# A change to a kernel

A Trainium2 kernel in raw Bass for eight cores. Each change is traced through the code before it is run; then its result is given, and at the end why.

## The inputs

From the reference program:

~~~python
D_MODEL = 2048
BATCH = 2
SEQ = 4096
DEPTH = 1
ROPE_THETA = 500000.0
EPS = 1e-6
A_GROUPS = 8
A_GROUP_DIM = 128
A_WIDTH = A_GROUPS * A_GROUP_DIM
CHUNK = 128
B_HEADS = 8
B_KV_HEADS = 2
B_HEAD_DIM = 128
B_WIDTH = B_HEADS * B_HEAD_DIM
IDX_HEADS = 16
IDX_DIM = 64
TOPK_MAX = 256
Q_BLOCK = 128
M_HEADS = 4
M_HEAD_DIM = 256
M_WIDTH = M_HEADS * M_HEAD_DIM
MEM_LEN = 256
SPLIT_SIZES = (
    A_WIDTH, A_WIDTH, A_WIDTH,
    B_WIDTH, B_KV_HEADS * B_HEAD_DIM, B_KV_HEADS * B_HEAD_DIM,
    B_WIDTH,
    IDX_HEADS * IDX_DIM, IDX_DIM, IDX_HEADS,
    M_WIDTH, M_WIDTH,
    D_MODEL, D_MODEL, D_MODEL,
)
D_IN = sum(SPLIT_SIZES)
SPLIT_OFFSETS = tuple(int(o) for o in np.cumsum(SPLIT_SIZES)[:-1])
def setup_inputs(seed: int = 0) -> dict:
    key = jax.random.key(seed)
    ks = jax.random.split(key, 24)
    f32 = jnp.float32
    nrm = lambda k, shape, scale: jax.random.normal(k, shape, f32) * scale
    L = DEPTH
    return {
        'x': jax.random.normal(ks[0], (BATCH, SEQ, D_MODEL), f32),
        'mem': jax.random.normal(ks[1], (BATCH, MEM_LEN, D_MODEL), f32),
        'positions': jnp.arange(SEQ, dtype=jnp.int32)[None, :]
                     + jax.random.randint(ks[2], (BATCH, 1), 0, 1024, dtype=jnp.int32),
        'norm_gain': 1.0 + nrm(ks[3], (L, D_MODEL), 0.01),
        'w_in': nrm(ks[4], (L, D_MODEL, D_IN), D_MODEL ** -0.5),
        'gmlp_ln_gain': 1.0 + nrm(ks[5], (L, A_WIDTH), 0.01),
        'gmlp_ln_bias': nrm(ks[6], (L, A_WIDTH), 0.01),
        'spatial_w': nrm(ks[7], (L, A_GROUPS, CHUNK, CHUNK), CHUNK ** -0.5),
        'spatial_b': 1.0 + nrm(ks[8], (L, A_GROUPS, CHUNK), 0.1),
        'w_branch_a': nrm(ks[9], (L, A_WIDTH, D_MODEL), A_WIDTH ** -0.5),
        'q_norm_gain': 1.0 + nrm(ks[10], (L, B_HEAD_DIM), 0.01),
        'k_norm_gain': 1.0 + nrm(ks[11], (L, B_HEAD_DIM), 0.01),
        'idx_k_ln_gain': 1.0 + nrm(ks[12], (L, IDX_DIM), 0.01),
        'idx_k_ln_bias': nrm(ks[13], (L, IDX_DIM), 0.01),
        'w_branch_b': nrm(ks[14], (L, B_WIDTH, D_MODEL), B_WIDTH ** -0.5),
        'mem_norm_gain': 1.0 + nrm(ks[15], (L, D_MODEL), 0.01),
        'w_mem_kv': nrm(ks[16], (L, D_MODEL, 2 * M_WIDTH), D_MODEL ** -0.5),
        'mem_q_norm_gain': 1.0 + nrm(ks[17], (L, M_HEAD_DIM), 0.01),
        'mem_k_norm_gain': 1.0 + nrm(ks[18], (L, M_HEAD_DIM), 0.01),
        'w_branch_m': nrm(ks[19], (L, M_WIDTH, D_MODEL), M_WIDTH ** -0.5),
        'w_out': nrm(ks[20], (L, D_MODEL, D_MODEL), D_MODEL ** -0.5),
    }
~~~

## The kernel

This version passes the check below. Parts that the changes do not touch are left out, as marked.

~~~python
import numpy as np
import concourse.bass as bass
import concourse.mybir as mybir
from concourse.bass_utils import run_bass_kernel_spmd
F32 = mybir.dt.float32
BF16 = mybir.dt.bfloat16
I32 = mybir.dt.int32
AF = mybir.ActivationFunctionType
ALU = mybir.AluOpType
AX = mybir.AxisListType
D = 2048
SEQ = 4096
# ... lines 13 to 32 left out
    def __init__(self, nc, name, table, counted, step=1):
# ... lines 34 to 36 left out
        self.step = step
        self.n = 0
    def mark(self, *event):
        self.n += self.step
        self.table[event] = self.n
        return self.sem
# ... lines 43 to 54 left out
        before, self.tenant[bank] = self.tenant[bank], drained
# ... lines 56 to 63 left out
    def tile(self, name, free, dtype):
        free = list(free)
        size = int(np.prod(free)) * (2 if dtype == BF16 else 4)
        off = self.top
        self.top += (size + 31) // 32 * 32
        assert self.top <= SBUF_HI, f"{name}: {self.top} > {SBUF_HI}"
        t = self.nc.alloc_sbuf_tensor_at(name, [128, int(np.prod(free))], dtype, offset=off)
        ap = t[:, :]
        if len(free) == 2:
            ap = ap.rearrange("p (a b) -> p a b", a=free[0], b=free[1])
        elif len(free) == 3:
            ap = ap.rearrange("p (a b c) -> p a b c", a=free[0], b=free[1], c=free[2])
        return ap
class Prog:
# ... lines 78 to 82 left out
        self.PE = self.counter("pe_done")
        self.ACT = self.counter("act_done")
        self.DVE = self.counter("dve_done")
        self.POOL = self.counter("pool_done")
        self.STAGE = self.counter("stage_done")
        self.CONST = self.counter("const_in", 16)
        self.GAIN = self.counter("gain_in", 16)
        self.X = [self.counter(f"x{i}_in", 16) for i in range(4)]
        self.POS = self.counter("pos_in", 16)
        self.WKV = self.counter("wkv_in", 16)
        self.W = [self.counter(f"w{i}_in", 16) for i in range(3)]
        self.WB = [self.counter(f"wb{i}_in", 16) for i in range(2)]
        self.CM = self.counter("mask_in", 16)
        self.LN = self.counter("gmlp_in", 16)
        self.XO = [self.counter(f"xo{i}_in", 16) for i in range(3)]
        self.Y = [self.counter(f"y{i}_out", 16) for i in range(3)]
        self.declare()
        self.plan()
    def counter(self, name, step=1):
        return Signal(self.nc, name, self.table.setdefault(name, {}), self.counted, step)
    def declare(self):
        def di(name, shape, dt=F32):
            return self.nc.dram_tensor(name, list(shape), dt, kind="ExternalInput").ap()
        self.xall = di("xall", [SEQ, D])
        self.xown = di("xown", [NOWN, D])
        self.pos_d = di("pos", [128, 32], I32)
        self.rows_d = di("rows", [128, NROWS])
        self.w_in = di("w_in", [D, D_IN])
        self.w_a = di("w_a", [1024, D])
        self.w_b = di("w_b", [1024, D])
        self.w_m = di("w_m", [1024, D])
        self.w_out = di("w_out", [D, D])
        self.w_mkv = di("w_mkv", [D, 2048])
        self.memx = di("memx", [256, D])
        self.gbc_d = di("gbc", [128, D])
        self.gmem_d = di("gmembc", [128, D])
        self.cols_d = di("cols", [128, NCOLS])
        self.lng_d = di("lng", [128, 1024])
        self.lnb_d = di("lnb", [128, 1024])
        self.wsT_d = di("wsT", [128, 8 * 128])
        self.sbt_d = di("sbt", [128, 8 * 128])
        self.cmneg_d = di("cmneg", [128, 512])
        self.pow2_d = di("pow2", [128, NIT + 2])
        self.y = self.nc.dram_tensor("y", [NOWN, D], F32, kind="ExternalOutput").ap()
    def plan(self):
        m = self.m = Mem(self.nc)
        self.psum = self.nc.alloc_psum_tensor("ps", [128, 8, 512], F32)
        self.ident = m.tile("ident", [128], BF16)
        self.ones = m.tile("ones", [128], BF16)
        self.cols = m.tile("cols", [NCOLS], F32)
        self.pow2 = m.tile("pow2", [NIT + 2], F32)
        row_top = m.top
        self.rows = m.tile("rows", [NROWS], F32)
        self.iwf = m.tile("iwf", [NB, 16], F32)
        self.cmnegb = m.tile("cmnegb", [512], BF16)
        self.bis = m.tile("bis", [16], F32)
        self.wtab = m.tile("wtab", [NIT + 2], F32)
        base = m.top
        self.kT = m.tile("kT", [2, SEQ], BF16)
        self.Vt = m.tile("Vt", [32, 256], BF16)
        self.ikT = m.tile("ikT", [SEQ], BF16)
        kvi_top = m.top
        self.hT = m.tile("hT", [16, NOWN], BF16)
        bt_top = m.top
        self.BT = m.tile("BT", [8, NOWN], BF16)
        wbase = m.top
        self.wbuf = [m.tile(f"w{i}", [16, 512], BF16) for i in range(2)]
        b1_top = m.top
        self.iqT = m.tile("iqT", [8, NOWN], BF16)
        self.qT = m.tile("qT", [8, NOWN], BF16)
        s_top = m.top
        self.Sb = [m.tile("S0", [SEQ], F32)]
        b1e_top = m.top
        self.diag = [m.tile(f"diag{i}", [16, 128], BF16) for i in range(2)]
        self.negmT = m.tile("negmT", [32, 128], BF16)
        self.Sb.append(m.tile("S1", [SEQ], F32))
        m.top = wbase
        self.relu = [m.tile(f"relu{i}", [512], BF16) for i in range(4)]
        self.Pb = [m.tile(f"P{i}", [512], BF16) for i in range(4)]
        self.negc = m.tile("negc", [1024], BF16)
        self.lmin = m.tile("lmin", [512], F32)
        self.rsum = [m.tile(f"rsum{i}", [512], F32) for i in range(2)]
        self.osb = [m.tile(f"osb{i}", [512], F32) for i in range(2)]
        self.junkb = m.tile("junkb", [SEQ], BF16)
        assert m.top <= b1_top
        m.top = b1_top
        self.x = [m.tile(f"x{i}", [D], F32) for i in range(4)]
        assert m.top == s_top
        m.top = bt_top
        self.hTt = [m.tile(f"hTt{i}", [16, 128], BF16) for i in range(3)]
        self.kn = [m.tile(f"kn{i}", [4, 256], BF16) for i in range(2)]
        assert m.top == wbase
        m.top = s_top
        xs_top = m.top
        self.xs = [m.tile(f"xs{i}", [D], BF16) for i in range(3)]
        self.gain = m.tile("gain", [D], F32)
        self.wkv = m.tile("wkv", [16, 592], BF16)
        self.cos24 = m.tile("cos24", [32, 24], F32)
        self.sin24 = m.tile("sin24", [32, 24], F32)
        self.rt = [m.tile(f"rt{i}", [128], F32) for i in range(4)]
        self.ikc = [m.tile(f"ikc{i}", [4, 64], F32) for i in range(2)]
        self.ikd = m.tile("ikd", [4, 128], BF16)
        self.xsm = [m.tile(f"xsm{i}", [8], F32) for i in range(4)]
        self.kss = [m.tile(f"kss{i}", [16], F32) for i in range(2)]
        self.qss = [m.tile(f"qss{i}", [16], F32) for i in range(2)]
        self.gqs = m.tile("gqs", [128], F32)
        self.qsq = m.tile("qsq", [128], F32)
        self.posi = m.tile("posi", [32], I32)
        self.posf = m.tile("posf", [32], F32)
        m.top = xs_top
        self.qn = [m.tile(f"qn{i}", [512], BF16) for i in range(4)]
        m.top = wbase
        self.identf = m.tile("identf", [128], F32)
        m.top = wbase + 16 * 512 * 2
        self.trig = [m.tile(f"trig{i}", [32, 24], F32) for i in range(5)]
        self.trig_i = self.trig[1].bitcast(I32)
        assert m.top <= b1_top
        m.top = b1_top
        self.MT = m.tile("MT", [8, NOWN], BF16)
        self.AT = m.tile("AT", [8, NOWN], BF16)
        self.zr = [m.tile(f"zr{i}", [512], BF16) for i in range(4)]
        b2_top = m.top
        self.mqT = m.tile("mqT", [8, NOWN], BF16)
        self.memT = m.tile("memT", [16, 256], BF16)
        self.kmT = m.tile("kmT", [8, 256], BF16)
        self.vm = m.tile("vm", [2, 1024], BF16)
        self.msq = [m.tile(f"msq{i}", [512], BF16) for i in range(4)]
        self.msd = [m.tile(f"msd{i}", [512], F32) for i in range(2)]
        self.mP = [m.tile(f"mP{i}", [512], BF16) for i in range(4)]
        self.gms = m.tile("gms", [8], F32)
        self.msm = [m.tile(f"msm{i}", [8], F32) for i in range(2)]
        m.top = b2_top
        self.mxs = [m.tile(f"mxs{i}", [D], BF16) for i in range(2)]
        m.top = b2_top
        self.vln = m.tile("vln", [NB, 1024], BF16)
        gv_top = m.top
        self.gv = m.tile("gv", [1024], F32)
        self.wsT = m.tile("wsT", [8, 128], BF16)
        self.vsm = [m.tile(f"vsm{i}", [16], F32) for i in range(4)]
        vt_top = m.top
        self.vt = [m.tile(f"vt{i}", [1024], F32) for i in range(3)]
        self.sgt = [m.tile(f"sgt{i}", [512], F32) for i in range(2)]
        self.wbr = [m.tile("wbr1", [8, 512], BF16)]
        m.top = b2_top
        self.accm = m.tile("accm", [4, NOWN], F32)
        m.top = gv_top
        self.sg = [m.tile(f"sg{i}", [512], F32) for i in range(2)]
        m.top = row_top
        self.sg.append(m.tile("sg2", [512], F32))
        m.top = vt_top
        self.xo = [m.tile(f"xo{i}", [512], F32) for i in range(3)]
        m.top = b2_top
        self.ot = [m.tile(f"ot{i}", [512], F32) for i in range(3)]
        m.top = base
        self.wbuf.append(m.tile("w2", [16, 512], BF16))
        b3_top = m.top
        self.mgain = m.tile("mgain", [D], F32)
        self.mx = [m.tile(f"mx{i}", [D], F32) for i in range(2)]
        m.top = b3_top
        self.wsf = m.tile("wsf", [8, 128], F32)
        self.sbt = m.tile("sbt", [8, 128], F32)
        self.lng = m.tile("lng", [1024], F32)
        self.lnb = m.tile("lnb", [1024], F32)
        self.wbr.insert(0, m.tile("wbr0", [8, 512], BF16))
        m.top = base
        self.mergedT = m.tile("mergedT", [16, NOWN], BF16)
        assert m.top <= kvi_top
# ... lines 250 to 259 left out
        b, before = self.banks.take(name, drained)
# ... lines 261 to 331 left out
        b, before = self.banks.take(("k", "ktr", g), (self.DVE, "k", "kT", g))
# ... lines 333 to 340 left out
        b, before = self.banks.take(("k", "itr", g), (self.ACT, "k", "ikT", g))
# ... lines 342 to 348 left out
    def act_sq(self, e, t):
# ... lines 350 to 352 left out
        e.activation(out=self.xs[t % 3], in_=self.x[t % 4], func=AF.Square, accum_out=self.xsm[t % 4][:, 0:1]).then_inc(self.ACT.mark("k", "sq", t), 1)
# ... lines 354 to 364 left out
    def act_keys(self, e, t):
# ... lines 366 to 372 left out
        for h in range(2):
            if t + h >= 1:
                e.wait_ge(*self.ACT.at("k", "ksq", *((t, 0) if h else (t - 1, 1))))
            e.activation(out=self.qsq, in_=ps[:, h * 128:(h + 1) * 128], func=AF.Square, scale=float(128 ** -0.5), accum_out=ks[:, 2 + h:3 + h]).then_inc(self.ACT.mark("k", "ksq", t, h), 1)
# ... lines 377 to 392 left out
        for which, tab in ((0, self.sin24), (1, self.cos24)):
# ... lines 394 to 411 left out
    def dve_trig(self, e):
# ... lines 413 to 417 left out
        e.tensor_tensor(out=ang, in0=self.posf.unsqueeze(2).to_broadcast([128, 32, 24]), in1=self.row(R_INV).unsqueeze(1).to_broadcast([128, 32, 24]), op=ALU.mult).then_inc(self.DVE.mark("k", "tg", 0), 1)
        e.wait_ge(*self.DVE.at("k", "tg", 0))
        for which in range(2):
            rr = self.trig[3 + which]
            if which == 1:
                e.tensor_scalar(out=ang, in0=ang, scalar1=PI / 2, scalar2=None, op0=ALU.add).then_inc(self.DVE.mark("k", "tg", 1), 1)
# ... lines 424 to 428 left out
            e.scalar_tensor_tensor(out=rr, in0=kf, scalar=-2 * PI, in1=ang, op0=ALU.mult, op1=ALU.add).then_inc(self.DVE.mark("k", "tg", 6 + which), 1)
# ... lines 430 to 488 left out
    def pool_rope(self, e, ev, x1, x2, cos, sin, tmp, before):
# ... lines 490 to 498 left out
        e.tensor_tensor(out=x2, in0=c, in1=d, op=ALU.add).then_inc(self.POOL.mark(*ev), 1)
    def pool_kv(self, e):
        e.wait_ge(*self.ACT.at("k", "trig", 1))
        e.wait_ge(*self.CONST.at("all"))
        for g in range(8):
# ... lines 504 to 506 left out
            e.tensor_tensor(out=ikc, in0=ikc, in1=self.row(R_GIK).unsqueeze(1).to_broadcast([128, 4, 64]), op=ALU.mult).then_inc(self.POOL.mark("k", "ikg", g), 1)
            e.wait_ge(*self.POOL.at("k", "ikg", g))
            e.tensor_tensor(out=ikc, in0=ikc, in1=self.row(R_BIK).unsqueeze(1).to_broadcast([128, 4, 64]), op=ALU.add).then_inc(self.POOL.mark("k", "ikb", g), 1)
            kn = self.kn[g % 2].rearrange("p t (h d) -> p t h d", h=2)
            cosk = self.cos24[:, ts, 0:16].unsqueeze(2).to_broadcast([128, 4, 2, 16])
            sink = self.sin24[:, ts, 0:16].unsqueeze(2).to_broadcast([128, 4, 2, 16])
# ... lines 513 to 519 left out
            e.tensor_copy(out=self.ikd.rearrange("p t (y d) -> p t y d", y=2), in_=ikc.unsqueeze(2).to_broadcast([128, 4, 2, 64])).then_inc(self.POOL.mark("k", "ikd", g), 1)
# ... lines 521 to 540 left out
        b, before = self.banks.take(("q", "tr", u), (self.DVE, "q", "T", u) if u < 16 else (self.ACT, "q", "T", u))
# ... lines 542 to 548 left out
    def act_q(self, e):
        for u in range(34):
            if u < 32:
# ... lines 552 to 558 left out
                else:
# ... lines 560 to 562 left out
                    for h in range(4):
# ... lines 564 to 567 left out
                        e.activation(out=self.qsq, in_=ps[:, h * 128:(h + 1) * 128], func=AF.Square, scale=float(128 ** -0.5), accum_out=ss[:, h:h + 1]).then_inc(self.ACT.mark("q", "sq", u, h), 1)
# ... lines 569 to 600 left out
    def pool_q(self, e):
        e.dma_start(out=self.cmnegb, in_=self.cmneg_d).then_inc(self.CM.mark("all"), 16)
        for u in range(32):
# ... lines 604 to 613 left out
            cos = self.cos24[:, 4 * i, f0:f0 + hd].unsqueeze(1).to_broadcast([128, nh, hd])
            sin = self.sin24[:, 4 * i, f0:f0 + hd].unsqueeze(1).to_broadcast([128, nh, hd])
# ... lines 616 to 654 left out
            while na < len(a) or nb < len(b):
                if nb == len(b) or (na < len(a) and na * len(b) <= nb * len(a)):
                    order.append(a[na])
                    na += 1
                else:
                    order.append(b[nb])
                    nb += 1
        return order
    def pe_prod(self, e, i, n):
        c, h = self.idx_steps(i)[n]
        p, sub = h // 2, h % 2
        half = slice(sub * 64, (sub + 1) * 64)
        b, before = self.banks.take(("prod", i, n), (self.ACT, "relu", i, n), n % 2)
        if before:
            e.wait_ge(*before[0].at(*before[1:]))
        e.matmul(self.bank(b), lhsT=self.iqT[half, p, i * 128:(i + 1) * 128], rhs=self.ikT[half, c * 512:(c + 1) * 512], start=True, stop=True).then_inc(self.PE.mark("prod", i, n), 1)
    def pe_idx(self, e, i, n):
        steps = self.idx_steps(i)
        c, h = steps[n]
        last = c == i
        if h == 0:
            b, before = self.banks.take(("score", i, c), (self.ACT, "S", i, c), (2, 7)[c % 2])
            if before:
                e.wait_ge(*before[0].at(*before[1:]))
        b = self.bank(self.banks.of(("score", i, c)))
        e.wait_ge(*self.ACT.at("relu", i, n))
        e.matmul(b, lhsT=self.diag[i % 2][:, h, :], rhs=self.relu[n % 4], start=(h == 0), stop=(h == 15 and not last)).then_inc(self.PE.mark("wsum", i, n), 1)
        if h == 15 and last:
            e.wait_ge(*self.CM.at("all"))
            e.matmul(b, lhsT=self.ident, rhs=self.cmnegb, start=False, stop=True).then_inc(self.PE.mark("masked", i), 1)
        if n + 2 < len(steps):
            self.pe_prod(e, i, n + 2)
    def act_relu(self, e, i, n):
        e.wait_ge(*self.PE.at("prod", i, n))
        back = self.idx_back(i, n, 4)
        if back:
            e.wait_ge(*self.PE.at("wsum", *back))
        e.activation(out=self.relu[n % 4], in_=self.bank(self.banks.of(("prod", i, n))), func=AF.Relu).then_inc(self.ACT.mark("relu", i, n), 1)
    def act_score(self, e, i, c):
        if i >= 2:
            e.wait_ge(*self.DVE.at("negc", i - 2, (4 * (i - 1) + 7) // 8 - 1))
        e.wait_ge(*(self.PE.at("masked", i) if c == i else self.PE.at("wsum", i, 16 * c + 15)))
        e.activation(out=self.Sb[i % 2][:, c * 512:(c + 1) * 512], in_=self.bank(self.banks.of(("score", i, c))), func=AF.Copy).then_inc(self.ACT.mark("S", i, c), 1)
    def pool_diag(self, e, i):
        if i >= 2:
            e.wait_ge(*self.PE.at("masked", i - 2))
        e.tensor_tensor(out=self.diag[i % 2], in0=self.ident.unsqueeze(1).to_broadcast([128, 16, 128]), in1=self.iwf[:, i, :].unsqueeze(2).to_broadcast([128, 16, 128]), op=ALU.mult).then_inc(self.POOL.mark("diag", i), 1)
    def dve_bis(self, e, i):
        S, nk = self.Sb[i % 2], 512 * (i + 1)
        Sv = S[:, 0:nk]
        hi0, lo0, mid, cnt, tmp, thr = (self.bis[:, j:j + 1] for j in range(6))
        DVE = self.DVE
        e.wait_ge(*self.ACT.at("S", i, i))
        e.tensor_reduce(out=hi0, in_=Sv, axis=AX.X, op=ALU.max).then_inc(DVE.mark("hi", i), 1)
        ls = slice(i * 512, (i + 1) * 512)
        e.tensor_scalar(out=self.lmin, in0=S[:, ls], scalar1=-1.0e29, scalar2=2.0e30, op0=ALU.is_lt, op1=ALU.mult).then_inc(DVE.mark("lm", i), 1)
        e.wait_ge(*DVE.at("lm", i))
        e.tensor_tensor(out=self.lmin, in0=self.lmin, in1=S[:, ls], op=ALU.add).then_inc(DVE.mark("lm2", i), 1)
        e.wait_ge(*DVE.at("lm2", i))
        e.tensor_reduce(out=lo0, in_=self.lmin, axis=AX.X, op=ALU.min).then_inc(DVE.mark("lo", i), 1)
        e.wait_ge(*DVE.at("lo", i))
        if i > 0:
            e.tensor_reduce(out=tmp, in_=S[:, 0:i * 512], axis=AX.X, op=ALU.min).then_inc(DVE.mark("lo2", i), 1)
            e.wait_ge(*DVE.at("lo2", i))
            e.tensor_tensor(out=lo0, in0=lo0, in1=tmp, op=ALU.min).then_inc(DVE.mark("lo3", i), 1)
            e.wait_ge(*DVE.at("lo3", i))
        e.tensor_tensor(out=tmp, in0=lo0, in1=lo0, op=ALU.mult).then_inc(DVE.mark("b1", i), 1)
        e.wait_ge(*DVE.at("b1", i))
        e.scalar_tensor_tensor(out=tmp, in0=hi0, scalar=hi0, in1=tmp, op0=ALU.mult, op1=ALU.add).then_inc(DVE.mark("b2", i), 1)
        e.wait_ge(*DVE.at("b2", i))
        e.tensor_scalar(out=tmp, in0=tmp, scalar1=1.0, scalar2=-1.0e-4, op0=ALU.add, op1=ALU.mult).then_inc(DVE.mark("b3", i), 1)
        e.wait_ge(*DVE.at("b3", i))
        e.tensor_tensor(out=lo0, in0=lo0, in1=tmp, op=ALU.add).then_inc(DVE.mark("b4", i), 1)
        e.wait_ge(*DVE.at("b4", i))
        e.tensor_tensor(out=tmp, in0=hi0, in1=lo0, op=ALU.subtract).then_inc(DVE.mark("b5", i), 1)
        e.wait_ge(*DVE.at("b5", i))
        e.tensor_scalar(out=tmp, in0=tmp, scalar1=1.0e-6, scalar2=None, op0=ALU.add).then_inc(DVE.mark("b6", i), 1)
        e.wait_ge(*DVE.at("b6", i))
        e.tensor_scalar(out=self.wtab, in0=self.pow2, scalar1=tmp, scalar2=None, op0=ALU.mult).then_inc(DVE.mark("b7", i), 1)
        e.wait_ge(*DVE.at("b7", i))
        e.tensor_tensor(out=mid, in0=lo0, in1=self.wtab[:, 0:1], op=ALU.add).then_inc(DVE.mark("mid", i, -1), 1)
        for k in range(NIT):
            e.wait_ge(*DVE.at("mid", i, k - 1))
            e.tensor_scalar(out=self.junkb[:, 0:nk], in0=Sv, scalar1=mid, scalar2=0.0, op0=ALU.is_ge, op1=ALU.add, accum_out=cnt).then_inc(DVE.mark("cnt", i, k), 1)
            e.wait_ge(*DVE.at("cnt", i, k))
            e.tensor_scalar(out=tmp, in0=cnt, scalar1=TOPK - 0.5, scalar2=self.wtab[:, k:k + 1], op0=ALU.is_ge, op1=ALU.mult).then_inc(DVE.mark("up", i, k), 1)
            e.wait_ge(*DVE.at("up", i, k))
            e.scalar_tensor_tensor(out=mid, in0=tmp, scalar=self.wtab[:, k + 1:k + 2], in1=mid, op0=ALU.subtract, op1=ALU.add).then_inc(DVE.mark("mid", i, k), 1)
        e.wait_ge(*DVE.at("mid", i, NIT - 1))
        e.tensor_tensor(out=thr, in0=mid, in1=self.wtab[:, NIT:NIT + 1], op=ALU.subtract).then_inc(DVE.mark("thr", i), 1)
        e.wait_ge(*DVE.at("thr", i))
        nt = 4 * (i + 1)
        for c8 in range((nt + 7) // 8):
            n8 = min(8, nt - c8 * 8)
            if c8 > 0:
                e.wait_ge(*self.PE.at("mT", i, c8 - 1))
            e.tensor_scalar(out=self.negc[:, 0:n8 * 128], in0=S[:, c8 * 1024:c8 * 1024 + n8 * 128], scalar1=thr, scalar2=-30000.0, op0=ALU.is_lt, op1=ALU.mult).then_inc(DVE.mark("negc", i, c8), 1)
            e.wait_ge(*self.PE.at("mT", i, c8))
            if i >= 1 and c8 == 0:
                e.wait_ge(*self.PE.at("sum", i - 1, 8 * i - 1))
            pb = self.bank_bf(self.banks.of(("mT", i, c8)))
            e.tensor_copy(out=self.negmT[:, c8 * 8:c8 * 8 + n8, :], in_=pb[:, 0:n8 * 128].rearrange("p (c t) -> p c t", c=n8)).then_inc(DVE.mark("negmT", i, c8), 1)
    def pe_mask(self, e, i, c8):
        n8 = min(8, 4 * (i + 1) - c8 * 8)
        b, before = self.banks.take(("mT", i, c8), (self.DVE, "negmT", i, c8), 3 + c8 % 2)
        if before:
            e.wait_ge(*before[0].at(*before[1:]))
        e.wait_ge(*self.DVE.at("negc", i, c8))
        pb = self.bank_bf(b)
        for t8 in range(n8):
            m = e.transpose(out=pb[:, t8 * 128:(t8 + 1) * 128], in_=self.negc[:, t8 * 128:(t8 + 1) * 128], identity=self.ident)
        m.then_inc(self.PE.mark("mT", i, c8), 1)
    def pe_logit(self, e, i, n):
        kvh, kt = self.att_steps(i)[n]
        b, before = self.banks.take(("logit", i, n), (self.ACT, "P", i, n), 3 + n % 2)
        if before:
            e.wait_ge(*before[0].at(*before[1:]))
        lg4 = self.bank(b).rearrange("p (h t) -> p h t", h=4)
        e.matmul(lg4, lhsT=self.kT[:, kvh, kt * 128:(kt + 1) * 128], rhs=self.qT[:, 4 * kvh:4 * kvh + 4, i * 128:(i + 1) * 128], start=True, stop=False)
        e.wait_ge(*self.DVE.at("negmT", i, kt // 8))
        e.matmul(lg4, lhsT=self.ident, rhs=self.negmT[:, kt, :].unsqueeze(1).to_broadcast([128, 4, 128]), start=False, stop=True).then_inc(self.PE.mark("logit", i, n), 1)
    def pe_att(self, e, i, n):
        nt = 4 * (i + 1)
        kvh, kt = self.att_steps(i)[n]
        if n + 1 < 2 * nt:
            self.pe_logit(e, i, n + 1)
        if kt == 0:
            for name, bank in (("o", 5), ("os", 6)):
                b, before = self.banks.take((name, i, kvh), (self.ACT, name, i, kvh), bank)
                if before:
                    e.wait_ge(*before[0].at(*before[1:]))
        e.wait_ge(*self.ACT.at("P", i, n))
        e.matmul(self.bank(5), lhsT=self.Vt[:, kt, kvh * 128:(kvh + 1) * 128], rhs=self.Pb[n % 4], start=(kt == 0), stop=(kt == nt - 1))
        e.matmul(self.bank(6), lhsT=self.ones, rhs=self.Pb[n % 4], start=(kt == 0), stop=(kt == nt - 1)).then_inc(self.PE.mark("sum", i, n), 1)
    def act_p(self, e, i, n):
        e.wait_ge(*self.PE.at("logit", i, n))
        back = self.att_back(i, n, 4)
        if back:
            e.wait_ge(*self.PE.at("sum", *back))
        e.activation(out=self.Pb[n % 4], in_=self.bank(self.banks.of(("logit", i, n))), func=AF.Exp).then_inc(self.ACT.mark("P", i, n), 1)
    def act_fin(self, e, i, kvh):
        e.wait_ge(*self.PE.at("sum", i, 4 * (i + 1) * (kvh + 1) - 1))
        if i >= 1:
            e.wait_ge(*self.POOL.at("BT", i - 1, kvh))
        e.activation(out=self.osb[kvh], in_=self.bank(5), func=AF.Copy).then_inc(self.ACT.mark("o", i, kvh), 1)
        e.activation(out=self.rsum[kvh], in_=self.bank(6), func=AF.Ln).then_inc(self.ACT.mark("os", i, kvh), 1)
        e.wait_ge(*self.ACT.at("os", i, kvh))
        e.activation(out=self.rsum[kvh], in_=self.rsum[kvh], func=AF.Exp, scale=-1.0).then_inc(self.ACT.mark("rs", i, kvh), 1)
    def pool_fin(self, e, i, kvh):
        e.wait_ge(*self.ACT.at("rs", i, kvh))
        four = lambda ap: ap.rearrange("p (h t) -> p h t", h=4)
        e.tensor_tensor(out=self.BT[:, 4 * kvh:4 * kvh + 4, i * 128:(i + 1) * 128], in0=four(self.osb[kvh]), in1=four(self.rsum[kvh]), op=ALU.mult).then_inc(self.POOL.mark("BT", i, kvh), 1)
    def pe_dsa(self, e):
        for kind, i, n in self.dsa_order():
            if kind == "prod0":
                e.wait_ge(*self.POOL.at("diag", i))
                self.pe_prod(e, i, 0)
                self.pe_prod(e, i, 1)
            elif kind == "idx":
                self.pe_idx(e, i, n)
            elif kind == "mask":
                self.pe_mask(e, i, n)
            elif kind == "logit0":
                self.pe_logit(e, i, 0)
            elif kind == "att":
                self.pe_att(e, i, n)
    def act_dsa(self, e):
# ... lines 822 to 896 left out
    def dve_gate_unit(self, e, site, XT, n, after=None):
# ... lines 898 to 903 left out
    def pool_gate_unit(self, e, site, XT, n, after=None):
# ... lines 905 to 915 left out
        b, before = self.banks.take((site, "ss", u), (self.ACT, site, "ln", u))
# ... lines 917 to 978 left out
        b, before = self.banks.take(("ms", u), (self.ACT, "mln", u))
# ... lines 980 to 1037 left out
    def act_mem(self, e):
        for t in range(2):
            sm = self.msm[t]
            e.wait_ge(*self.X[t].at("m", t))
            e.activation(out=self.mxs[t], in_=self.mx[t], func=AF.Square, accum_out=sm[:, 0:1]).then_inc(self.ACT.mark("m", "sq", t), 1)
# ... lines 1043 to 1160 left out
    def pool_gmlp(self, e):
        e.wait_ge(*self.LN.at("all"))
        e.affine_select(out=self.wsf, in_=self.wsf, pattern=[[0, 8], [1, 128]], compare_op=ALU.is_ge, fill=0.0, base=0, channel_multiplier=-1).then_inc(self.POOL.mark("tril"), 1)
# ... lines 1164 to 1172 left out
        for i in range(NB):
# ... lines 1174 to 1177 left out
            e.tensor_tensor(out=self.vln[:, i, :], in0=t1, in1=self.lnb, op=ALU.add).then_inc(self.POOL.mark("vln", i), 1)
# ... lines 1179 to 1243 left out
    def dve_sg(self, e, i):
# ... lines 1245 to 1248 left out
        for gh in range(2):
            t1 = self.sgt[gh]
            e.wait_ge(*self.PE.at("sg", i, gh))
            e.tensor_tensor(out=t1, in0=self.bank(self.banks.of(("sg", i, gh))), in1=self.sbt[:, gh * 4:(gh + 1) * 4, :].rearrange("p g t -> p (g t)"), op=ALU.add).then_inc(self.DVE.mark("sgb", i, gh), 1)
# ... lines 1253 to 1265 left out
    def pool_merge(self, e):
        for n in range(96):
# ... lines 1268 to 1273 left out
            if bi > 0:
# ... lines 1275 to 1278 left out
                e.tensor_tensor(out=dst, in0=self.accm[:, nn, hs], in1=self.sg[n % 3], op=ALU.add).then_inc(self.POOL.mark("merged", n), 1)
# ... lines 1280 to 1346 left out
    def dve_out(self, e):
        for n in range(32):
# ... lines 1349 to 1352 left out
            e.tensor_tensor(out=self.ot[n % 3], in0=self.bank(self.banks.of(("out", n))), in1=self.xo[n % 3], op=ALU.add).then_inc(self.DVE.mark("res", n), 1)
# ... lines 1354 to 1478 left out
def kernel(**inputs):
# ... lines 1480 to 1482 left out
    out = np.zeros((2, SEQ, D), np.float32)
# ... lines 1484 to 1490 left out
~~~

## The check

Each version is built for the chip and then run in the instruction-level simulator with its race detector on. The run must end, and the outputs must be finite and agree with the reference within bounds. A version can fail by a data race, a semaphore race, a deadlock, NaN or inf, wrong values, a read of memory that it has not written, or a refusal by the build. The simulator fills memory that was never written with NaN and refuses most reads of bytes that still belong to an earlier tile.

## Change 1, to the kernel above

~~~diff
--- before.py
+++ after.py
@@ -735,7 +735,7 @@
         e.tensor_tensor(out=mid, in0=lo0, in1=self.wtab[:, 0:1], op=ALU.add).then_inc(DVE.mark("mid", i, -1), 1)
         for k in range(NIT):
             e.wait_ge(*DVE.at("mid", i, k - 1))
-            e.tensor_scalar(out=self.junkb[:, 0:nk], in0=Sv, scalar1=mid, scalar2=0.0, op0=ALU.is_ge, op1=ALU.add, accum_out=cnt).then_inc(DVE.mark("cnt", i, k), 1)
+            e.tensor_scalar(out=self.junkb[:, 0:1].to_broadcast([128, nk]), in0=Sv, scalar1=mid, scalar2=0.0, op0=ALU.is_ge, op1=ALU.add, accum_out=cnt).then_inc(DVE.mark("cnt", i, k), 1)
             e.wait_ge(*DVE.at("cnt", i, k))
             e.tensor_scalar(out=tmp, in0=cnt, scalar1=TOPK - 0.5, scalar2=self.wtab[:, k:k + 1], op0=ALU.is_ge, op1=ALU.mult).then_inc(DVE.mark("up", i, k), 1)
             e.wait_ge(*DVE.at("up", i, k))
~~~

### Trace

1. The diff has one hunk, in `dve_bis`. The counting `tensor_scalar` now writes `self.junkb[:, 0:1].to_broadcast([128, nk])` in place of `self.junkb[:, 0:nk]`. The input `Sv`, the scalar `mid`, both ops, `accum_out=cnt` and the increment `DVE.mark("cnt", i, k)` are unchanged. No PSUM bank, semaphore value or allocation changes.

2. Shapes. `junkb` is `m.tile("junkb", [SEQ], BF16)`, a [128, 4096] bf16 view. The slice `[:, 0:1]` is [128, 1], and broadcasting stretches its size-1 free dim to `nk = 512 * (i + 1)`. For i=0 this gives [128, 512], for i=3 [128, 2048], and for i=7 (if that block exists) [128, 4096]. `Sv = S[:, 0:nk]` has the same shape each time, so element counts match. The Trainium skill's page on DVE write accounting says that the written elements must equal exactly those promised by the destination pattern. A step-0 dim of count nk still promises nk writes, and the stream produces nk.

3. Is the operand legal? The partition dim is untouched, with 128 partitions stepping one row. The later dim has step 0 and count nk, and an engine operand consists of step and count pairs. The code already reads through step-0 views, but those are inputs, so they settle nothing about an output. The Trainium skill warns about repeated destination elements for DMA and does not say so for a VectorE output. No printed line refuses it, and the remaining doubt is a builder check that is not visible.

4. Does the position-by-position result matter? Bytes 0 and 1 of each `junkb` row get nk values of 0.0 or 1.0 in turn, and the last one stays. In the printed lines `junkb` appears only in its allocation and here. The next instruction, `up`, reads `cnt`; later `negc` is recomputed from `S` and `thr`. No printed line reads `junkb`.

5. Does the count survive? `cnt` accumulates the comparison results through `op1=ALU.add`, and the accumulator belongs to the engine rather than the output bytes. It does not read `junkb` back. For i=0, k=0 the sum over 512 comparisons goes to `cnt`, the same number as before. For i=7 at most 4096 fits fp32 exactly. `cnt` is column 3 of `self.bis`, a separate fp32 tile, so the collapsed output cannot overwrite it.

6. Perf modes. Could two ports write one address out of order? The 2x_1P mode needs 16-bit tensors with step ±1, which the fp32 `Sv` already rules out. The `tensor_scalar` form that writes out its accumulator is not among those that enter the 2-port modes. Whichever value landed last would in any case go unread by the printed lines.

7. Ordering between trips. Trip k=0 writes column 0 and increments `cnt`. The code then waits on `("cnt", i, 0)`, issues `up`, waits on it, issues `mid`, and trip 1 waits on `("mid", i, 0)`. Hence each write to column 0 has completed before the next. The middle and last trips run through the same chain. Across blocks, `thr` waits on `("mid", i, NIT - 1)`, which follows the last `cnt`; the next `dve_bis` comes later on the same engine. Previously the trips shared the whole range 0:nk, so no new pair of accesses arises.

8. Space and aliasing. From `wbase`: relu takes 4096 bytes, P 4096, negc 2048, lmin 2048, rsum 4096 and osb 4096, so `junkb` starts at 20480 and ends at 28672. The two wbuf tiles end at 32768, where `iqT` begins. The allocation is kept, and the written bytes are a subset of the old ones: 2 per partition instead of up to 8192. Could a reader meet unwritten bytes in columns 1 and up? That would need a reader of `junkb`, and step 4 finds none printed. Users of the overlaid `wbuf` meet fewer conflicts than before.

9. Semaphores. `mark("cnt", i, k)` still adds one per trip, so every later DVE count is the same, and no wait was removed.

10. Forecast: the version should pass. The riskiest new access is the step-0 bf16 output. Its result is discarded, and `e.wait_ge(*DVE.at("cnt", i, k))` orders it before the next trip. The leading alternative is a build refusal of a repeated-element output; a race report within a single instruction is less likely.

Verdict before the run: it passes the check (chance of passing: 85 in 100).

### Result

The version was refused by the build.

~~~text
AssertionError: TensorScalarPtr output 0 (junkb_80): the access pattern [[4096, 128], [0, 512]] ([step, count] pairs, steps in elements) names some elements more than once. No semaphore wait can go between two writes of one instruction, and bass does not define which of them stays (an accumulating DMA loses additions). Name each element once, or split the instruction into several, each waiting for the one before to complete.
  line 1419, in build_program: block.vector(prog.vector_program)
  line 1384, in vector_program: self.dve_dsa(e)
  line 833, in dve_dsa: self.dve_bis(e, i)
  line 738, in dve_bis: e.tensor_scalar(out=self.junkb[:, 0:1].to_broadcast([128, nk]), in0=Sv, scalar1=mid, scalar2=0.0, op0=ALU.is_ge, op1=ALU.add, accum_out=cnt).then_inc(DVE.mark("cnt", i, k), 1)
~~~

## Trying a fix

The build refuses output 0 of the counting `tensor_scalar`, the tile `junkb`. Its pattern `[[4096, 128], [0, 512]]` is 128 partitions one 4096-element row apart, then step 0 counted 512 times: the nk of i=0. The changed `out=self.junkb[:, 0:1].to_broadcast([128, nk])` therefore names one element 512 times per partition. The other printed `to_broadcast` operands are inputs, which may repeat. A repair needs distinct result positions within each instruction, yet should keep the scratch narrow. Splitting the count into pieces of at most 1024 columns does both: each piece reuses `junkb[:, 0:w]` after waiting for the one before. The partial counts need columns of their own and a sum into `cnt`. Restoring `0:nk` would undo the change.

~~~diff
--- before.py
+++ after.py
@@ -736,5 +736,10 @@
         for k in range(NIT):
             e.wait_ge(*DVE.at("mid", i, k - 1))
-            e.tensor_scalar(out=self.junkb[:, 0:1].to_broadcast([128, nk]), in0=Sv, scalar1=mid, scalar2=0.0, op0=ALU.is_ge, op1=ALU.add, accum_out=cnt).then_inc(DVE.mark("cnt", i, k), 1)
+            parts = (nk + 1023) // 1024
+            for c in range(parts):
+                w = min(1024, nk - c * 1024)
+                e.tensor_scalar(out=self.junkb[:, 0:w], in0=S[:, c * 1024:c * 1024 + w], scalar1=mid, scalar2=0.0, op0=ALU.is_ge, op1=ALU.add, accum_out=self.bis[:, 8 + c:9 + c]).then_inc(DVE.mark("part", i, k, c), 1)
+                e.wait_ge(*DVE.at("part", i, k, c))
+            e.tensor_reduce(out=cnt, in_=self.bis[:, 8:8 + parts], axis=AX.X, op=ALU.add).then_inc(DVE.mark("cnt", i, k), 1)
             e.wait_ge(*DVE.at("cnt", i, k))
             e.tensor_scalar(out=tmp, in0=cnt, scalar1=TOPK - 0.5, scalar2=self.wtab[:, k:k + 1], op0=ALU.is_ge, op1=ALU.mult).then_inc(DVE.mark("up", i, k), 1)
~~~

Every output now names each element once. Each piece is waited for before `junkb` is reused, and the reduction sees completed partials. At most four partials occupy `bis` columns 8 to 11, beside the six in use and inside its 16. Their sum is at most 4096, exact in fp32. Later DVE totals move with `mark`, and their waits follow the table. The remaining risks are a hidden user of those columns, a reduction over a single column, and a ceiling on the count; all look small. Chance of passing: 90 in 100.

The patched version passed the check.

The run confirms that distinct result positions satisfy the build and that the split count agrees with the reference; the patched version was not run on a chip. The patch cures the fault for the check. It gives up the one-element target: up to 1024 columns are written, with added waits and a reduction per trip. The piece width and the partial columns were tested together. The `junkb` allocation, still `[SEQ]`, could be cut to 1024 elements if no left-out line uses more of it; that was not run.

## Why change 1 failed

The deciding rule comes from the build's message: one instruction may not name an output element more than once, because no wait can go between its two writes and bass does not define which stays. That no printed line reads `junkb` does not exempt it. Before the change, `self.junkb[:, 0:nk]` gave each result an element of its own.

On a chip. The build refuses this version, so no program exists and nothing reaches a chip.

The trace in hindsight. Step 3 went wrong. It reached the right operand and wrote that step-0 views as inputs "settle nothing about an output", then closed with "No printed line refuses it", taking the absence of a printed refusal as leave to pass. The Trainium skill's DMA page also says to name each destination element once, though for DMA; the trace noted the warning and set it aside.

Step 4 said of the nk values that "the last one stays", but the message says that bass does not define which of them stays. Step 6 treated the order of the writes as harmless because the value goes unread, which the rule does not consider. Step 7's "no new pair of accesses arises" holds only between trips: within one trip the new output writes column 0 nk times, and those are the pairs that the message refuses. Step 10 named refusal of a repeated-element output as the leading alternative but ranked it below a pass. Steps 5 and 8 hold: the patched version still relies on exact counts up to 4096 and on the unchanged allocation. The run of the patched version showed no second fault.

To carry over. When a change alters the view that an instruction writes, for example into a `to_broadcast` view, write out its [step, count] pairs: if they name an element more than once, as a step of 0 with a count above 1 does, the build refuses the instruction, even for a discarded result.
